# A change to a kernel

A Trainium2 kernel in raw Bass. Each change is traced through the code before it is run; then its result is given, and at the end why.

## The inputs

From the reference program:

~~~python
D_MODEL = 1024
BATCH = 1
SEQ = 256
DEPTH = 1
D_MIX = D_MODEL
POOL_WIDTH = D_MIX // 4
POOL_WINDOWS = (2, 4, 8, 16)
N_POOL_GROUPS = len(POOL_WINDOWS)
POOL_GROUP_DIM = POOL_WIDTH // N_POOL_GROUPS
SSD_WIDTH = D_MIX - POOL_WIDTH
SSD_HEAD_DIM = 64
SSD_HEADS = SSD_WIDTH // SSD_HEAD_DIM
SSD_GROUPS = 4
SSD_HEADS_PER_GROUP = SSD_HEADS // SSD_GROUPS
SSD_STATE = 128
SSD_CONV = 4
SSD_CHUNK = 128
SSD_CONV_DIM = SSD_WIDTH + 2 * SSD_GROUPS * SSD_STATE
IN_PROJ_DIM = POOL_WIDTH + SSD_WIDTH + SSD_CONV_DIM + SSD_HEADS
N_EXPERT_GROUPS = 4
EXPERTS_PER_GROUP = 8
N_EXPERTS = N_EXPERT_GROUPS * EXPERTS_PER_GROUP
TOP_K = 2
EXPERT_FF = 512
MOE_BLOCK = 128
NORM_EPS = 1e-6
MEM_LEN = 256
MLA_NOPE = 128
MLA_ROPE = 64
MLA_V = 128
MLA_HEADS = D_MODEL // MLA_V
MLA_KV_RANK = 256
GLA_HEADS = 4
GLA_DK = D_MODEL // 2 // GLA_HEADS
GLA_DV = D_MODEL // GLA_HEADS
GLA_GATE_RANK = 16
GLA_GATE_NORMALIZER = 16.0
GLA_CHUNK = 64
MEM_HEADS = 4
MEM_DQK = 64
N_BRANCHES = 3
def setup_inputs(seed=0):
    out = dict(first_inputs(seed))
    for name, value in second_inputs(seed + 1).items():
        if name != "x":
            out[name + "_2"] = value
    return out
def setup_inputs(seed=0):
    import zlib
    import numpy as np
    out = dict(_drawn_inputs(seed))
    spreads = {}
    factors = {'conv_b': 2.973,
     'b_group': 8.0,
     'b_router': 3.723,
     'g_mix_2': 3.92,
     'b_gate_2': 27.073,
     'g_ckv_2': 32.594,
     'g_q_nope_2': 35.291,
     'g_k_nope_2': 38.649,
     'g_q_rope_2': 53.38,
     'g_k_rope_2': 47.509,
     'b_gla_gate_2': 25.459,
     'g_gla_out_2': 72.471,
     'g_mem_2': 28.91,
     'g_q_mem_2': 28.091,
     'g_k_mem_2': 22.442,
     'g_ffn_2': 12.485}
    for name, (base, spread) in spreads.items():
        noise = np.random.default_rng([zlib.crc32(name.encode()), seed]).standard_normal(out[name].shape)
        drawn = base * np.exp(spread * noise) if base else spread * noise
        out[name] = __import__('jax').numpy.asarray(drawn.astype(out[name].dtype))
    for name, factor in factors.items():
        out[name] = (out[name] * factor).astype(out[name].dtype)
    return out
~~~

## The kernel

This version passes the check below. Parts that the changes do not touch are left out, as marked.

~~~python
from contextlib import ExitStack
import numpy as np
import concourse.bass as bass
from concourse import mybir
ALU = mybir.AluOpType
ACT = mybir.ActivationFunctionType
AX = mybir.AxisListType
F32 = mybir.dt.float32
F32R = mybir.dt.float32r
I32 = mybir.dt.int32
U32 = mybir.dt.uint32
P = 128
D = 1024
T = 256
TT = T // P
KD = D // P
EPS = 1e-6
POOL_W, SSD_W, HEADS, HD, GROUPS, STATE, CONV = 256, 768, 12, 64, 4, 128, 4
RPG = HEADS // GROUPS
# ... lines 20 to 100 left out
class PsumBanks:
# ... lines 102 to 106 left out
    def fill(self, pe, name, reader):
        n = len(self.order)
        if n >= 8:
            r, k = self.order[n - 8]
            pe.wait_ge(self.drained[r], k + 1)
        assert name not in self.by, name
        self.by[name] = (n % 8, reader, self.count[reader])
        self.order.append((reader, self.count[reader]))
        self.count[reader] += 1
        return self.banks[n % 8]
    def full(self, name, ins):
        ins.then_inc(self.filled[self.by[name][1]], 1)
    def wait_drained(self, pe, name):
        _, r, k = self.by[name]
        pe.wait_ge(self.drained[r], k + 1)
    def wait_filled(self, eng, name):
        _, r, k = self.by[name]
        eng.wait_ge(self.filled[r], k + 1)
    def read(self, eng, name, reader):
        b, r, k = self.by[name]
        assert r == reader and k == self.seen[reader], (name, r, k, self.seen[reader])
        eng.wait_ge(self.filled[r], k + 1)
        return self.banks[b]
    def release(self, name, ins, eng):
        _, r, k = self.by[name]
        self.seen[r] += 1
        ins.then_inc(self.drained[r], 1)
        eng.wait_ge(self.drained[r], k + 1)
class WeightRing:
    def __init__(self, ps, slots, landed):
        self.ps, self.slots, self.landed = ps, slots, landed
        self.n, self.loads, self.taken, self.free_at = len(slots), 0, 0, {}
    def take(self, pe):
        k = self.taken
        self.taken += 1
        pe.wait_ge(self.landed[k % self.n], 16 * (k // self.n + 1))
        return self.slots[k % self.n]
    def last_use(self, bank_name, k=None):
        self.free_at[self.taken - 1 if k is None else k] = bank_name
# ... lines 146 to 151 left out
    def load(self, sp, view, src, need=None):
# ... lines 153 to 159 left out
        sp.dma_start(view(self.slots[s]), src).then_inc(self.landed[s], 16)
def build(nc, a, out):
    ctx = ExitStack()
    with ctx:
        def sb(name, cols, dt=F32, parts=P):
# ... lines 165 to 186 left out
        hT = v3(hT_sb[:, :], KD)
        g1b, g1b_r = twin("gate1_rows", D)
        g2b, g2b_r = twin("gate2_rows", D)
        fnw = sb("final_norm_rows", D)
# ... lines 191 to 201 left out
        work, work_r = twin("work", 14840)
# ... lines 203 to 213 left out
        def flat(v):
            return v.rearrange("p a b -> p (a b)")
        m1 = area(work[:, :])
        xn_f = m1(TT * D)
        xn = v3(xn_f, TT)
        mixT = v3(xn_f, KD)
# ... lines 220 to 223 left out
        cv_f, ce_f = m1(4 * T), m1(4 * T)
# ... lines 225 to 237 left out
        prevT = v3(r_mem(GROUPS * RPG * HD), GROUPS)
# ... lines 239 to 260 left out
        slot_rows, gate_rows = m3(2 * T), m3(2 * T)
# ... lines 262 to 264 left out
        ysum, obr = v3(m2(TT * D), TT), v3(m2(TT * D), TT)
# ... lines 266 to 307 left out
        S = {}
# ... lines 309 to 312 left out
        ps = PsumBanks(banks, {r: ev(f"bank_filled_for_{r}") for r in ("dve", "act")},
                       {r: ev(f"bank_drained_by_{r}") for r in ("dve", "act")})
        ps2 = PsumBanks(banks, {r: ev(f"late_bank_filled_for_{r}") for r in ("dve", "act")},
                        {r: ev(f"late_bank_drained_by_{r}") for r in ("dve", "act")})
        slots = [ring_mem[:, i * 4096:(i + 1) * 4096] for i in range(6)]
        ring = WeightRing(ps, slots[:4], [ev(f"weights_landed_{i}") for i in range(4)])
        low_slots = [ring_mem_r[:, i * 4096:(i + 1) * 4096] for i in range(4)]
        high_slots = [ring_mem_r[:, i * 4096:(i + 1) * 4096] for i in (4, 5)]
        ring2 = WeightRing(ps2, slots[:4], [ev(f"late_weights_landed_{i}") for i in range(4)])
# ... lines 322 to 325 left out
        ss, ss_w = tiny(TT), tiny(TT)
        rs = tiny(40)
# ... lines 328 to 343 left out
        sel1, sel2, sel = (v3(route_area(TT * NE), TT) for _ in range(3))
# ... lines 345 to 347 left out
        dest = [tiny(TT) for _ in range(2)]
# ... lines 349 to 354 left out
        ang, rn, cosv, sinv = (v3(tiny(TT * NI), TT) for _ in range(4))
        mxs, sums, inverse = ([tiny(TT) for _ in range(m)] for m in (3, 3, 4))
        hss = tiny(40)
        def k_rows(w, cols):
            return w.rearrange("(k p) n -> p k n", p=P)[:, :, cols]
# ... lines 360 to 363 left out
        def cols_of(n, k=KD):
            return lambda s: s[:, 0:k * n].rearrange("p (k n) -> p k n", k=k)
# ... lines 366 to 368 left out
        IN_ORDER = (2, 3, 4, 5, 0, 1)
        MEM_SLOTS = [(0, 512), (512, 512), (1024, 256)]
# ... lines 371 to 377 stand in the diff
        LATE_B = [(O_GATE + 512, 512)]
        FFN_LOAD = len(LATE_A) + 1 + len(LATE_B) + 2
# ... lines 380 to 384 left out
        def _(pe):
            mm = nc.tensor.matmul
            def transposes(ps, name, reader, pieces):
                bank = ps.fill(pe, name, reader)
                for src, col in pieces:
                    n, w = src.shape[0], src.shape[1]
                    last = nc.tensor.transpose(bank[0:w, col:col + n], src, ident[0:n, 0:n])
                ps.full(name, last)
            def all_channels(ps, name, src):
                for j in range(4):
                    transposes(ps, f"{name}{j}", ("dve", "act")[j % 2],
                               [(src[:, t, (2 * j + b) * P:(2 * j + b + 1) * P], b * T + t * P)
                                for b in range(2) for t in range(TT)])
            fresh = [None]
            def input_block(j):
                if fresh[0] and j % 2 == 0:
                    banks_, name = fresh[0]
                    banks_.wait_drained(pe, f"{name}{j // 2}")
                    if j == KD - 2:
                        fresh[0] = None
            def tokens_out(ps, name, reader, lhs, w, width, col=0, k=KD):
                for t in range(TT):
                    bank = ps.fill(pe, f"{name}t{t}", reader)
                    for j in range(k):
                        input_block(j)
                        last = mm(bank[:, 0:width], lhs[:, j, t * P:t * P + P], w[:, j, col:col + width],
                                  start=(j == 0), stop=(j == k - 1))
                    ps.full(f"{name}t{t}", last)
            def channels_out(ps, name, reader, lhs, w, col):
                bank = ps.fill(pe, name, reader)
                for b in range(2):
                    for j in range(KD):
                        input_block(j)
# ... lines 418 to 423 stand in the diff
            def ada(n):
                w = cols_of(512)(ring.take(pe))
                if n == 0:
                    pe.wait_ge(ev("c_gated"), 1)
                bank = ps.fill(pe, f"ada{n}", "act")
                for k in range(KD):
# ... lines 430 to 432 left out
                ps.full(f"ada{n}", last)
                ring.last_use(f"ada{n}")
            def ada_spread(n):
                ps.wait_drained(pe, f"ada{n}")
                bank = ps.fill(pe, f"adaT{n}", "dve")
# ... lines 438 to 443 left out
                ps.full(f"adaT{n}", last)
            for n in ADA1:
                ada(n)
# ... lines 447 to 449 left out
            pe.wait_ge(ev("x_normed"), 1)
            all_channels(ps, "h1", xn)
# ... lines 452 to 505 left out
            bank = ps.fill(pe, "pool", "act")
            for b in range(2):
                last = mm(bank[:, b * T:b * T + T], wpool[:, b, :], diff[:, b, :], start=True, stop=True)
            ps.full("pool", last)
            def beside(step):
                for what, n, *t in BESIDE[step]:
                    if what == "ada":
                        ada(n)
                    elif what == "adaT":
                        ada_spread(n)
                    else:
                        t, part, width, col = (n, 0, 256, 0) if what == "mk" else (
                            t[0], n, (256, 512, 256)[n], 256 if n == 0 else 0)
                        if t == 0 and (what == "mk" or n):
                            mem_w[part] = (cols_of(MEM_SLOTS[part][1])(ring.take(pe)), ring.taken - 1)
                        w, k = mem_w[part]
                        name = f"mk{t}" if what == "mk" else f"mv{n}{t}"
                        bank = ps.fill(pe, name, "dve" if what == "mk" else "act")
                        for j in range(KD):
                            last = mm(bank[:, 0:width], memT[:, j, t * P:t * P + P], w[:, j, col:col + width],
                                      start=(j == 0), stop=(j == KD - 1))
                        ps.full(name, last)
                        if t and what == "mv":
                            ring.last_use(name, k)
# ... lines 530 to 535 stand in the diff
                last = mm(bank[:, 0:RPG * HD], xtok[:, 0, SSD_W + g * P:SSD_W + g * P + P],
                          xcd[:, g * RPG * HD:(g + 1) * RPG * HD], start=True, stop=True)
                ps.full(f"state{g}", last)
            def pair_products(n):
                t, g = divmod(n, GROUPS)
                bank = ps.fill(pe, f"cb{n}", "dve")
                last = mm(bank[:, 0:P], xb[:, 6 + g, t * P:t * P + P], xb[:, 10 + g, t * P:t * P + P],
                          start=True, stop=True)
                ps.full(f"cb{n}", last)
            pair_products(0)
            for n in range(TT * GROUPS):
# ... lines 547 to 553 stand in the diff
                    h = RPG * g + r
                    last = mm(bank[:, r * HD:r * HD + HD], seg2[n % 2][:, r, :], xdt[:, t, h * HD:h * HD + HD],
                              start=True, stop=True)
                ps.full(f"yd{n}", last)
                if t:
# ... lines 559 to 574 stand in the diff
            pe.wait_ge(ev("router_loaded"), 32)
            tokens_out(ps, "router", "dve", hT, wr, EG + NE)
            pe.wait_ge(ev("chosen"), 1)
            bank = ps.fill(pe, "rank", "dve")
# ... lines 579 to 583 left out
            ps.full("rank", last)
            pe.wait_ge(ev("block_experts"), 1)
            bank = ps.fill(pe, "experts", "dve")
            last = mm(bank[0:1, 0:P], be, ident, start=True, stop=True)
            ps.full("experts", last)
# ... lines 589 to 592 left out
            def gather(i):
                pe.wait_ge(ev("slots_picked"), i + 1)
                for k in range(KD):
                    dst = (gA, gB)[k // 4][:, (k % 4) * P:(k % 4) * P + P]
                    for t in range(TT):
                        last = mm(dst, xn[:, t, k * P:k * P + P], pick[:, t, :], start=(t == 0), stop=(t == TT - 1))
# ... lines 599 to 718 left out
            pe.wait_ge(ev("x_normed"), 3)
# ... lines 720 to 736 left out
            taken = [None]
# ... lines 738 to 758 left out
            def fill(lvl):
                for nm, n, t in FILLS[lvl]:
                    width = 320 if nm == "ckv" else 512
                    if t == 0:
                        taken[0] = cols_of(width)(ring2.take(pe))
                    bank = ps2.fill(pe, f"{nm}{n}t{t}", "act")
                    for j in range(KD):
                        last = mm(bank[:, 0:width], hT[:, j, t * P:t * P + P], taken[0][:, j, :], start=(j == 0),
                                  stop=(j == KD - 1))
                    ps2.full(f"{nm}{n}t{t}", last)
                    if t:
                        ring2.last_use(f"{nm}{n}t1")
# ... lines 771 to 814 left out
            w = cols_of(2048, 2)(ring2.take(pe))
            for n in range(4):
                tokens_out(ps2, f"kv{n}", "act", ckT, w, 512, col=n * 512, k=2)
            ring2.last_use("kv3t1")
# ... lines 819 to 837 left out
                return ([qnT[:, h, :], qrT[lo:lo + 64, h // 2, :]], [knT[:, h, :], krT[lo:lo + 64, :]])
            attention(MH, mla_args, EH, lambda h: lambda k: kv[:, k, h * 256 + P:h * 256 + 256], VD, True)
# ... lines 840 to 849 stand in the diff
                                                 for b in range(2) for t in range(TT)])
            fresh[0] = (ps2, "h4")
            def parts(n, k, width):
                ring2.take(pe)
                low = low_slots[(FFN_LOAD + n) % 4]
                pe.wait_ge(ev("low_parts"), n + 1)
                return cols_of(width, k)(high_slots[n % 2]), cols_of(width, k)(low)
            for n in range(8):
                wH, wL = parts(n, KD, 512)
                for b in range(2):
                    bank = ps2.fill(pe, f"up{n}{b}", "act")
                    for c in range(2):
                        for j in range(KD):
                            input_block(j)
                            at = (2 * b + c) * P
                            for m, (w_, h_) in enumerate(((wH, hH), (wH, hL), (wL, hH))):
                                last = mm(bank[:, c * T:c * T + T], w_[:, j, at:at + P], h_[:, j, :],
                                          start=(j == 0 and m == 0), stop=(j == KD - 1 and m == 2))
                    ps2.full(f"up{n}{b}", last)
                ring2.last_use(f"up{n}1")
            accs = [ps2.fill(pe, f"down{t}{n}", "dve") for t in range(TT) for n in range(2)]
            for g in range(8):
                wH, wL = parts(8 + g, 4, D)
                pe.wait_ge(ev("ffn_squared"), 2 * g + 2)
                for m, acc_ in enumerate(accs):
# ... lines 875 to 879 left out
                    if g == 7:
                        ps2.full(f"down{t}{n}", last)
                    elif m == 3:
                        last.then_inc(ev("down_weights_used"), 1)
                ring2.last_use((ev("down_weights_used"), g + 1))
        @block.scalar
        def _(act):
            do = Chained(act, ev("act_step"))
            A = nc.scalar.activation
            def raise_(name):
                act.sem_inc(ev(name), 1)
            def drain(ps, name, pairs, scale=None, shift=None):
                bank = ps.read(act, name, "act")
                for n, (dst, src) in enumerate(pairs(bank)):
                    sc, sh = (scale[n] if scale else 1.0), (shift[n] if shift else 0.0)
                    ins = A(dst, src, ACT.Identity, bias=sh, scale=sc)
                    if n == len(pairs(bank)) - 1:
                        ps.release(name, ins, act)
# ... lines 898 to 905 left out
            do(A(ctmp, prm[:, 0:8], ACT.Tanh, scale=0.5))
            raise_("c_tanh")
# ... lines 908 to 914 stand in the diff
                ada_row(n)
            ps.wait_drained(act, "adaT3")
            to_channels(ps, "h1", hT, modc[:, 8:16], modc[:, 0:8])
            act.wait_ge(ev("memory_loaded"), 16)
# ... lines 919 to 925 stand in the diff
                    if j < 7:
                        drain(ps, f"xb{j}", lambda bank: [(raw[:, 2 * j:2 * j + 2, 3:3 + T], v3(bank[:, :], 2))])
                act.wait_ge(ev("conv_batch"), n + 1)
                w = 4 if n < 3 else 2
                do(A(ce[:, 0:w, :], cv[:, 0:w, :], ACT.Tanh))
                raise_("conv_tanh")
            act.wait_ge(ev("dt_abs"), 1)
            do(A(flat(dta), flat(dta), ACT.Exp, scale=-1.0))
            do(A(flat(dta), flat(dta), ACT.Ln, bias=1.0))
            do(A(nega, alog_b, ACT.Exp))
# ... lines 936 to 940 left out
            do(A(dte, dte, ACT.Exp))
            do(A(eacs, acs[:, 1, :], ACT.Exp))
            raise_("decay_exps")
            def segment_exps(t):
                for g in range(GROUPS):
                    n = t * GROUPS + g
                    act.wait_ge(ev("segment_sums"), n + 1)
                    do(A(segs[n], segs[n], ACT.Exp))
# ... lines 949 to 953 left out
            for t in range(TT):
                if t:
                    segment_exps(1)
                for lo, hi in (((0, 4), (4, 8), (8, 10)) if t == 0 else ((0, 4), (4, 6))):
                    drain(ps, f"xs{t}_{lo}", lambda bank: [(xtok[:, t, lo * P:hi * P], bank[:, 0:(hi - lo) * P])])
            for t in range(TT):
                do(A(zt[t], z[:, t, :], ACT.Tanh))
            raise_("z_tanh")
            drain(ps, "pool", lambda bank: [(mixT[:, b, :], bank[:, b * T:b * T + T]) for b in range(2)],
                  [prm[:, ROWS["pool_scale"] + b:ROWS["pool_scale"] + b + 1] for b in range(2)])
            for step in BESIDE:
                for what, n, *t in step:
                    if what == "ada":
# ... lines 967 to 970 left out
            for j in range(3):
                drain(ps, f"yT{j}", lambda bank: [(mixT[:, 2 + 2 * j + b, :], bank[:, b * T:b * T + T]) for b in range(2)],
                      [prm[:, ROWS["ssd_norm_w"] + 2 * j + b:ROWS["ssd_norm_w"] + 2 * j + b + 1] for b in range(2)])
# ... lines 974 to 980 stand in the diff
            raise_("group_exps")
            act.wait_ge(ev("top_gap"), 1)
            do(A(e2, v2, ACT.Exp))
# ... lines 984 to 989 left out
            def slots_in(i, lc):
                act.wait_ge(ev("gather_filled"), i * 2 + 1)
                for k in range(4):
                    ins = A(xeT[:, k, :], gA[:, k * P:k * P + P], ACT.Identity, scale=modc[:, 32 + k:33 + k],
# ... lines 994 to 997 left out
            def hidden_out(i):
                act.wait_ge(ev("hidden_filled"), i * 2 + 1)
                A(hs[:, 0:512], hA[:, :], ACT.Identity).then_inc(ev("hidden_out_by_act"), 1)
            def gate_tanh(i):
                act.wait_ge(ev("hidden_transposed"), i * 2 + 1)
                A(ge, tA[:, :], ACT.Tanh, scale=0.5).then_inc(ev("gate_tanhs"), 1)
            def rows_out(m):
                act.wait_ge(ev("rows_filled_for_act"), m + 1)
                act.wait_ge(ev("parts_filled"), m * 4 + 1)
                A(osb[:, 0:512], oA[:, :], ACT.Identity).then_inc(ev("rows_out_by_act"), 1)
            def turn(i, lc, first):
# ... lines 1009 to 1013 left out
                if first:
                    act.wait_ge(ev("lead_filled"), 2)
                    lc(A(gate_rows, oB[:, :], ACT.Identity))
# ... lines 1017 to 1024 left out
            rows_out(last_pair)
            act.wait_ge(ev("mem_keys_transposed"), 1)
            A(flat(kmT), tA[:, :], ACT.Identity).then_inc(ev("mem_keys_out"), 1)
# ... lines 1028 to 1038 stand in the diff
            do(A(flat(cosv), flat(rn), ACT.Sin))
            raise_("rope_tables")
            def gate_tanhs(name, buf, cols=None):
                act.wait_ge(ev(f"gate_logits_{name}"), 1)
                for t in range(TT):
                    v_ = buf[:, t, :] if cols is None else buf[:, t, cols]
                    do(A(v_, v_, ACT.Tanh, scale=0.5))
                raise_(f"gate_tanhs_{name}")
            gate_tanhs("2", gates2)
            drain(ps2, "mqT", lambda bank: [(flat(qmT), bank[:, :])])
            def attention(heads, first, scale, causal, width, fill=()):
                for h in range(heads + 3):
                    if h < len(fill):
                        fill[h]()
# ... lines 1053 to 1055 left out
                    if h < heads:
                        n = first + h
                        act.wait_ge(ev("scores_maxed"), n + 1)
                        for t in range(TT):
                            at, w = ((0, P), (P, T))[t] if causal else (t * T, T)
                            v_ = pr[n % 3][:, at:at + w]
                            do(A(v_, v_, ACT.Exp, bias=mxs[n % 3][:, t:t + 1], scale=scale,
                                 accum_out=sums[n % 3][:, t:t + 1]))
# ... lines 1064 to 1070 left out
            def gla_channels(nm, dst, b, scale):
                drain(ps2, f"{nm}{b}", lambda bank: [(flat(dst)[:, b * 512:b * 512 + 512], bank[:, :])], [scale])
# ... lines 1073 to 1093 left out
            for j in range(2):
                drain(ps2, f"cum{j}", lambda bank: [(flat(gbT)[:, j * 512:j * 512 + 512], bank[:, :])])
# ... lines 1096 to 1104 left out
            drain(ps2, "cross", lambda bank: [(flat(att[2]), bank[:, :])])
# ... lines 1106 to 1119 left out
            for t in range(TT):
                do(A(v3(ksqs[t], MH), v3(kv[:, t, :], MH)[:, :, 0:NOPE], ACT.Square))
            raise_("k_squares")
            gate_tanhs("0a", gates0, slice(0, 512))
            drain(ps2, "krT", lambda bank: [(krT, bank[:, 0:T])])
            for j in range(4):
                drain(ps2, f"qnT{j}", lambda bank: [(flat(qnT)[:, j * 512:j * 512 + 512], bank[:, :])],
                      [prm[:, ROWS["g_q_nope"]:ROWS["g_q_nope"] + 1]])
            for j in range(2):
                drain(ps2, f"qrT{j}", lambda bank: [(flat(qrT)[:, j * 512:j * 512 + 512], bank[:, :])])
            for j in range(4):
                drain(ps2, f"knT{j}", lambda bank: [(flat(knT)[:, j * 512:j * 512 + 512], bank[:, :])],
                      [prm[:, ROWS["g_k_nope"]:ROWS["g_k_nope"] + 1]])
            gate_tanhs("0b", gates0, slice(512, 1024))
            attention(MH, EH, (NOPE + ROPE) ** -0.5, True, VD)
            to_channels(ps2, "ysT", hT, 0.5, None)
            def high_part(n):
                k = FFN_LOAD + n
                act.wait_ge(ring2.landed[k % 4], 16 * (k // 4 + 1))
                if n >= 2:
                    ring2.wait_used(act, k - 2)
                do(A(high_slots[n % 2], slots[k % 4], ACT.Identity))
                raise_("high_parts")
            high_part(0)
# ... lines 1144 to 1151 stand in the diff
                for b in range(2):
                    c = 2 * j + b
                    do(A(hH[:, c, :], bank[:, b * T:b * T + T], ACT.Identity,
                         scale=prm[:, ROWS["g_ffn"] + c:ROWS["g_ffn"] + c + 1]))
                raise_("ffn_input_high")
            for n in range(8):
                for b in range(2):
# ... lines 1159 to 1161 left out
                    bank = ps2.read(act, f"up{n}{b}", "act")
                    ps2.release(f"up{n}{b}", A(relu[b], bank[:, :], ACT.Relu), act)
                    do(A(flat(aH[n])[:, b * 512:b * 512 + 512], relu[b], ACT.Square))
# ... lines 1165 to 1169 left out
        def _(dve):
# ... lines 1171 to 1173 left out
            def raise_(name):
                dve.sem_inc(ev(name), 1)
            def ts(out_, in_, s1, op0, s2=None, op1=ALU.bypass):
                return V.tensor_scalar(out_, in_, s1, s2, op0, op1)
            def tt(out_, x_, y_, op):
                return V.tensor_tensor(out_, x_, y_, op)
            def stt(out_, x_, s_, y_, op0, op1):
                return V.scalar_tensor_tensor(out_, x_, s_, y_, op0, op1)
            def rsqrt(dst, n, sums_, width):
                v, w = rt[0][:, 0:n], rt[1][:, 0:n]
                at = 0
                for m, wd in (width if isinstance(width, list) else [(n, width)]):
                    do(ts(v[:, at:at + m], sums_[:, at:at + m], 1.0 / wd, ALU.mult, EPS, ALU.add))
                    at += m
                do(ts(w.bitcast(I32), v.bitcast(I32), 1, ALU.logical_shift_right))
                do(ts(dst.bitcast(I32), w.bitcast(I32), -1.0, ALU.mult, 1597463007.0, ALU.add))
                for _ in range(3):
                    do(tt(w, dst, dst, ALU.mult))
                    do(stt(w, w, -0.5, v, ALU.mult, ALU.mult))
                    do(stt(dst, w, 1.5, dst, ALU.add, ALU.mult))
            def times_sigmoid(dst, tanh_half, y_):
                do(stt(dst, tanh_half, 1.0, y_, ALU.add, ALU.mult))
            def to_channels(ps, name, dst, scale, shift):
                for j in (0, 2):
                    bank = ps.read(dve, f"{name}{j}", "dve")
                    for b in range(2):
# ... lines 1200 to 1207 left out
                        if b:
                            ps.release(f"{name}{j}", ins, dve)
# ... lines 1210 to 1220 stand in the diff
            do(ts(cs, prm[:, 0:8], 0.5, ALU.mult))
            dve.wait_ge(ev("c_tanh"), 1)
# ... lines 1223 to 1226 left out
            normalize(xn, x)
            raise_("x_normed")
            def ada_place(n):
                bank = ps.read(dve, f"adaT{n}", "dve")
                part, half = n // 2, n % 2
                if part in (2, 5):
                    rows = (g1b if part == 2 else g2b)[:, half * 512:half * 512 + 512]
# ... lines 1234 to 1239 left out
                ps.release(f"adaT{n}", ins, dve)
            for n in ADA1:
                ada_place(n)
            to_channels(ps, "h1", hT, modc[:, 8:16], modc[:, 0:8])
            normalize(mem_x, mem_x)
# ... lines 1245 to 1291 left out
            def widen(dst, src, by, blocks):
                do(tt(dst[:, blocks, PAD:PAD + T], src[:, blocks, PAD:PAD + T], src[:, blocks, PAD - by:PAD - by + T],
                      ALU.add))
            def group_mean(g, src):
                p0, b = 64 * (g % 2), g // 2
                do(tt(diff[p0:p0 + 64, b, :], src[p0:p0 + 64, b, PAD:PAD + T], prc[p0:p0 + 64, b, :], ALU.mult))
            both, last_ = slice(0, 2), slice(1, 2)
# ... lines 1299 to 1315 left out
            do(tt(heads(xcd), heads(xdt[:, 0, :]), over(dte, HD, 2), ALU.mult))
            raise_("xcd_ready")
# ... lines 1318 to 1326 stand in the diff
                ps.release(f"cb{n}", tt(seg2[n % 2], segs[n], over(bank[:, 0:P], RPG, 1), ALU.mult), dve)
            def beside(step):
                for what, n, *t in BESIDE[step]:
                    if what == "adaT":
                        ada_place(n)
                    elif what == "mk":
                        bank = ps.read(dve, f"mk{n}", "dve")
                        ps.release(f"mk{n}", V.tensor_copy(mk[:, n * EH * EQ:(n + 1) * EH * EQ], bank[:, 0:256]), dve)
            sq = ce_f[:, 0:SSD_W]
            def gate_tile(t):
# ... lines 1337 to 1348 stand in the diff
                if n == 1:
                    dve.wait_ge(ev("z_tanh"), 1)
                    for t_ in range(TT):
                        times_sigmoid(z[:, t_, :], zt[t_], z[:, t_, :])
                if n == GROUPS:
                    gate_tile(0)
                if t:
                    bank = ps.read(dve, f"yo{g}", "dve")
                    ps.release(f"yo{g}", tt(heads(ybuf), heads(bank[:, 0:GW]),
# ... lines 1358 to 1360 left out
            rsqrt(rs[:, 0:TT * GROUPS], TT * GROUPS, gss, GW)
            for t in range(TT):
# ... lines 1363 to 1378 stand in the diff
                rsqrt(rs[:, 0:n], n, hss[:, 0:n], width)
# ... lines 1380 to 1387 stand in the diff
            for t in range(TT):
                bank = ps.read(dve, f"routert{t}", "dve")
                ps.release(f"routert{t}", tt(lg[:, t, :], bank[:, 0:EG + NE], rb, ALU.add), dve)
# ... lines 1391 to 1501 left out
            def add_parts(m, t):
                if t == 0:
                    dve.wait_ge(ev("parts_added"), m * 4 + 1)
                for n_, src in enumerate((oA, oB)):
                    dve.wait_ge(ev("parts_filled"), m * 4 + (2 * t + n_ + 2))
                    dst = acc[:, t, n_ * 512:n_ * 512 + 512]
                    tt(dst, src[:, :], dst, ALU.add).then_inc(ev("parts_added"), 1)
# ... lines 1509 to 1552 left out
            for t in range(TT):
                do(tt(acc[:, t, :], acc[:, t, :], g2b[:, :], ALU.mult))
                do(tt(x[:, t, :], x[:, t, :], acc[:, t, :], ALU.add))
                raise_("x_updated")
            dve.wait_ge(ev("final_rows_loaded"), 16)
# ... lines 1558 to 1564 stand in the diff
            do(tt(rs2, rs1, rs1, ALU.mult))
            do(tt(ss_w, ss_w, rs2, ALU.mult))
            rsqrt(rs2, TT, ss_w, D)
            do(tt(rs2, rs2, rs1, ALU.mult))
            for t in range(TT):
                do(ts(xn[:, t, :], acc[:, t, :], rs2[:, t:t + 1], ALU.mult))
            raise_("x_normed")
            to_channels(ps2, "h3", hT, prm[:, ROWS["g_mix"]:ROWS["g_mix"] + 8], None)
# ... lines 1573 to 1598 left out
            def gate_logits(br, name, buf, rows, halves=(0, 1)):
                dve.wait_ge(ev(f"gate_bias_loaded_{br}"), 16)
                for n in halves:
                    for t in range(TT):
                        cols = slice(n * 512, n * 512 + 512)
# ... lines 1604 to 1734 left out
            for t in range(TT):
                qh = v3(q[t], MH)
                do(tt(qh[:, :, 0:NOPE], qh[:, :, 0:NOPE], over(rs[:, t * MH:(t + 1) * MH], NOPE, 2), ALU.mult))
                do(tt(qh[:, :, NOPE:], qh[:, :, NOPE:], over(rs[:, (TT + t) * MH:(TT + t + 1) * MH], ROPE, 2), ALU.mult))
# ... lines 1739 to 1744 left out
            rsqrt(rs[:, 0:TT * MH], TT * MH, hss, NOPE)
            for t in range(TT):
                kh = v3(kv[:, t, :], MH)[:, :, 0:NOPE]
                do(tt(kh, kh, over(rs[:, t * MH:(t + 1) * MH], NOPE, 2), ALU.mult))
            raise_("mla_k_ready")
            gate_logits(0, "0b", gates0, fnw, (1,))
            def first_heads_done():
                ps2.wait_drained(dve, f"o_{EH + MH // 2 - 1}")
                dve.wait_ge(ev("gate_tanhs_0a"), 1)
                add_gated_branch(gates0, cols=slice(0, D // 2))
# ... lines 1755 to 1757 left out
            add_gated_branch(gates0, cols=slice(D // 2, D))
            raise_("branches_summed")
            to_channels(ps2, "ysT", hT, 0.5, None)
            def low_part(n):
                dve.wait_ge(ev("high_parts"), n + 1)
                at = (FFN_LOAD + n) % 4
                do(tt(low_slots[at], slots[at], high_slots[n % 2].bitcast(F32), ALU.subtract))
# ... lines 1765 to 1778 stand in the diff
                dve.wait_ge(ev("ffn_input_high"), j + 1)
                for b in range(2):
# ... lines 1781 to 1783 left out
                    if b:
                        ps2.release(f"h4{j}", ins, dve)
                    else:
                        do(ins)
            for n in range(8):
                for b in range(2):
                    dve.wait_ge(ev("ffn_high"), 2 * n + b + 1)
                    do(tt(relu[b], relu[b], relu[b], ALU.mult))
                    high = flat(aH[n])[:, b * 512:b * 512 + 512].bitcast(F32)
                    do(tt(flat(aL[n])[:, b * 512:b * 512 + 512], relu[b], high, ALU.subtract))
# ... lines 1794 to 1797 left out
            for t in range(TT):
                for n in range(2):
                    bank = ps2.read(dve, f"down{t}{n}", "dve")
                    dst = x[:, t, n * 512:n * 512 + 512]
                    ps2.release(f"down{t}{n}", tt(dst, bank[:, :], dst, ALU.add), dve)
                    raise_("output_ready")
        @block.gpsimd
        def _(pool):
            def rows_of(dst, src, name):
                pool.dma_start(dst, src.partition_broadcast(P)).then_inc(ev(name), 16)
# ... lines 1808 to 1819 left out
            pool.dma_start(flat(prc), a["pool_table"]).then_inc(ev("pool_table_loaded"), 16)
# ... lines 1821 to 1836 left out
            pool.wait_ge(ev("x_updated"), 2)
            rows_of(g1b[:, :], a["b_gate_2"][0][2 * D:3 * D], "gate_bias_loaded_2")
            pool.wait_ge(ev("x_updated"), 4)
            rows_of(g2b[:, :], a["b_gate_2"][0][D:2 * D], "gate_bias_loaded_1")
            pool.wait_ge(ev("x_updated"), 6)
# ... lines 1842 to 1846 left out
        def _(sp):
            sp.dma_start(cst[:, :], a["const"]).then_inc(ev("constants_loaded"), 16)
            def load_rows(name, src, rows):
                sp.dma_start(prm_rows[ROWS[name]:ROWS[name] + rows, 0:P], src).then_inc(ev("param_rows_loaded"), 16)
# ... lines 1851 to 1878 left out
            def load_w13(part, es, wait=None):
                for b, e in es:
                    if wait:
                        wait(3 * b + part)
                    src = w13[bass.ds(e, 1), part * 512:part * 512 + 512, :]
                    sp.dma_start(slots[3 * b + part].rearrange("p (k n) -> p k n", k=4),
                                 src.rearrange("e (k p) n -> (e p) k n", p=P)).then_inc(xw_landed[3 * b + part], 16)
            def load_w2(es, wait=None, slot=2):
                for b, e in es:
# ... lines 1888 to 1890 left out
                    src = w2[bass.ds(e, 1), :, :]
                    sp.dma_start(slots[at].rearrange("p (k n) -> p k n", k=4),
                                 src.rearrange("e (k p) n -> (e p) k n", p=P)).then_inc(xw_landed[at], 16)
# ... lines 1894 to 1980 left out
~~~

## The check

Each version is built for the chip and then run in the instruction-level simulator with its race detector on. The run must end, and the outputs must be finite and agree with the reference within bounds. A version can fail by a data race, a semaphore race, a deadlock, NaN or inf, wrong values, a read of memory that it has not written, or a refusal by the build. The simulator fills memory that was never written with NaN and refuses most reads of bytes that still belong to an earlier tile. The race detector takes semaphore waits and drains, with what follows from them, as order. Queue order serves between TensorE's matmuls and transposes, except in the row-tile case below; on another engine it does not order a compute instruction's write after an earlier compute instruction's read, whatever the distance. It also counts as data races, when nothing orders them, two engines on one PSUM bank and 32-partition quadrant, reads included; two matmuls from different row tiles of one tiling mode into one bank and quadrant; and two Pool instructions in which different Q7 cores both read or both write the same 16 partitions, the cores being counted from each operand's start partition. A wait on an engine's compute instruction covers its earlier compute instructions. Most reads of SBUF or PSUM bytes last written under another tensor's name are refused, padding included.

## Change 1, to the kernel above

~~~diff
--- before.py
+++ after.py
@@ -371,7 +371,7 @@
         BESIDE = [[("ada", 4), ("mk", 0), ("mk", 1), ("adaT", 4)], [("mv", 0, 0), ("mv", 0, 1), ("ada", 5), ("adaT", 5)],
                   [("ada", 6), ("mv", 1, 0), ("adaT", 6)], [("mv", 1, 1), ("ada", 7), ("adaT", 7)],
                   [("ada", 8), ("mv", 2, 0), ("adaT", 8)], [("mv", 2, 1), ("ada", 9), ("adaT", 9)],
-                  [("ada", 10), ("adaT", 10)], [("ada", 11), ("adaT", 11)]]
+                  [], [], [("ada", 10), ("adaT", 10), ("ada", 11), ("adaT", 11)]]
         LATE_A = [(O_MQ, 256), (O_GATE + 2048, 512), (O_GATE + 2560, 512), (O_GQ, 512), (O_GK, 512), (O_GA, 16),
                   (O_GV, 512), (O_GV + 512, 512), (O_GR, 512), (O_GR + 512, 512), (O_Q, 512), (O_Q + 512, 512),
                   (O_Q + 1024, 512), (O_CKV, 320), (O_GATE + 1024, 512), (O_GATE + 1536, 512), (O_GATE, 512)]
@@ -418,6 +418,17 @@
                         last = mm(bank[:, b * T:b * T + T], w[:, j, col + b * P:col + b * P + P], lhs[:, j, :],
                                   start=(j == 0), stop=(j == KD - 1))
                 ps.full(name, last)
+            def by_tiles(ps, ring_, name, lhs):
+                ws = [cols_of(512)(ring_.take(pe)) for _ in range(2)]
+                for t in range(TT):
+                    for n, w in enumerate(ws):
+                        bank = ps.fill(pe, f"{name}{n}t{t}", "dve")
+                        for j in range(KD):
+                            input_block(j)
+                            last = mm(bank[:, :], lhs[:, j, t * P:t * P + P], w[:, j, :], start=(j == 0), stop=(j == KD - 1))
+                        ps.full(f"{name}{n}t{t}", last)
+                for n in range(2):
+                    ring_.last_use(f"{name}{n}t{TT - 1}", ring_.taken - 2 + n)
             pe.wait_ge(ev("constants_loaded"), 16)
             pe.wait_ge(ev("param_rows_loaded"), 192)
             transposes(ps, "params", "dve", [(prm_rows[0:NROWS, 0:P], 0), (prm_rows[0:48, P:2 * P], NROWS)])
@@ -530,6 +541,7 @@
             mem_w = {}
             for j in range(4):
                 ps.wait_drained(pe, f"memT{j}")
+            beside(0)
             pe.wait_ge(ev("xcd_ready"), 1)
             for g in range(GROUPS):
                 bank = ps.fill(pe, f"state{g}", "dve")
@@ -547,7 +559,8 @@
                 t, g = divmod(n, GROUPS)
                 if n + 1 < TT * GROUPS:
                     pair_products(n + 1)
-                beside(n)
+                if n:
+                    beside(n)
                 ps.wait_drained(pe, f"cb{n}")
                 bank = ps.fill(pe, f"yd{n}", "dve")
                 for r in range(RPG):
@@ -559,16 +572,14 @@
                     bank = ps.fill(pe, f"yo{g}", "dve")
                     last = mm(bank[:, 0:RPG * HD], xb[:, 10 + g, P:2 * P], prevT[:, g, :], start=True, stop=True)
                     ps.full(f"yo{g}", last)
+            beside(TT * GROUPS)
             pe.wait_ge(ev("ssd_normed"), 1)
             for j in range(3):
                 transposes(ps, f"yT{j}", "act", [(yv[:, t, (2 * j + b) * P:(2 * j + b + 1) * P], b * T + t * P)
                                                 for b in range(2) for t in range(TT)])
             for j in range(3):
                 ps.wait_drained(pe, f"yT{j}")
-            for n in range(2):
-                w = cols_of(512)(ring.take(pe))
-                tokens_out(ps, f"mix{n}", "dve", mixT, w, 512)
-                ring.last_use(f"mix{n}t1")
+            by_tiles(ps, ring, "mix", mixT)
             pe.wait_ge(ev("x_normed"), 2)
             all_channels(ps, "h2", xn)
             fresh[0] = (ps, "h2")
@@ -840,10 +851,7 @@
             pe.wait_ge(ev("branches_summed"), 1)
             all_channels(ps2, "ysT", ysum)
             fresh[0] = (ps2, "ysT")
-            for n in range(2):
-                w = cols_of(512)(ring2.take(pe))
-                tokens_out(ps2, f"wo{n}", "dve", hT, w, 512)
-                ring2.last_use(f"wo{n}t1")
+            by_tiles(ps2, ring2, "wo", hT)
             pe.wait_ge(ev("x_normed"), 4)
             for j in range(4):
                 transposes(ps2, f"h4{j}", "dve", [(xn[:, t, (2 * j + b) * P:(2 * j + b + 1) * P], b * T + t * P)
@@ -908,7 +916,7 @@
             act.wait_ge(ev("x_loaded"), 16)
             for t in range(TT):
                 do(A(hT_sb[:, 0:D], x[:, t, :], ACT.Square, accum_out=ss[:, t:t + 1]))
-            raise_("squares")
+                raise_("squares")
             def ada_row(n):
                 drain(ps, f"ada{n}", lambda bank: [(mrow[n % 2], bank[:, :])])
             for n in ADA1:
@@ -919,7 +927,7 @@
             act.wait_ge(ev("x_normed"), 1)
             for t in range(TT):
                 do(A(ring_mem[:, 4 * 4096:4 * 4096 + D], mem_x[:, t, :], ACT.Square, accum_out=ss[:, t:t + 1]))
-            raise_("squares")
+                raise_("squares")
             act.wait_ge(ev("pads_zeroed"), 1)
             for n in range(4):
                 for j in (2 * n, 2 * n + 1):
@@ -974,7 +982,7 @@
             for t in range(TT):
                 act.wait_ge(ev("x_updated"), 0 + t + 1)
                 do(A(hT_sb[:, 0:D], x[:, t, :], ACT.Square, accum_out=ss[:, t:t + 1]))
-            raise_("squares")
+                raise_("squares")
             to_channels(ps, "h2", hT, modc[:, 32:40], modc[:, 24:32])
             act.wait_ge(ev("group_shifted"), 1)
             do(A(flat(gtm), flat(gtm), ACT.Exp))
@@ -1028,11 +1036,11 @@
             for t in range(TT):
                 act.wait_ge(ev("x_updated"), 2 + t + 1)
                 do(A(hT_sb[:, 0:D], x[:, t, :], ACT.Square, accum_out=ss[:, t:t + 1]))
-            raise_("squares")
+                raise_("squares")
             for t in range(TT):
                 act.wait_ge(ev("x_updated"), 4 + t + 1)
                 do(A(hT_sb[:, 0:D], acc[:, t, :], ACT.Square, accum_out=ss_w[:, t:t + 1]))
-            raise_("squares")
+                raise_("squares")
             to_channels(ps2, "h3", hT, prm[:, ROWS["g_mix"]:ROWS["g_mix"] + 8], None)
             act.wait_ge(ev("angles_ready"), 1)
             do(A(flat(sinv), flat(ang), ACT.Sin))
@@ -1144,8 +1152,8 @@
             high_part(1)
             for t in range(TT):
                 act.wait_ge(ev("x_updated"), 6 + t + 1)
-                do(A(flat(ysum)[:, 0:D], x[:, t, :], ACT.Square, accum_out=ss[:, t:t + 1]))
-            raise_("squares")
+                do(A(fnw[:, :], x[:, t, :], ACT.Square, accum_out=ss[:, t:t + 1]))
+                raise_("squares")
             for j in range(4):
                 ps2.wait_filled(act, f"h4{j}")
                 bank = ps2.banks[ps2.by[f"h4{j}"][0]]
@@ -1210,11 +1218,12 @@
                         else:
                             do(ins)
             norm_no = [0]
-            def normalize(dst, src):
-                norm_no[0] += 1
+            def normalize(dst, src, tiles=range(TT)):
+                norm_no[0] += len(tiles)
                 dve.wait_ge(ev("squares"), norm_no[0])
-                rsqrt(rs[:, 0:TT], TT, ss, D)
-                for t in range(TT):
+                cols = slice(tiles[0], tiles[-1] + 1)
+                rsqrt(rs[:, cols], len(tiles), ss[:, cols], D)
+                for t in tiles:
                     do(ts(dst[:, t, :], src[:, t, :], rs[:, t:t + 1], ALU.mult))
             bank = ps.read(dve, "params", "dve")
             ps.release("params", V.tensor_copy(prm[:, :], bank[:, 0:NROWS + 48]), dve)
@@ -1318,9 +1327,6 @@
             for t in range(TT):
                 do(tt(heads(yv[:, t, :]), heads(xtok[:, t, 0:SSD_W]), over(dskip_b, HD, 2), ALU.mult))
             GW = RPG * HD
-            for g in range(GROUPS):
-                bank = ps.read(dve, f"state{g}", "dve")
-                ps.release(f"state{g}", V.tensor_copy(prevT[:, g, :], bank[:, 0:GW]), dve)
             def decayed_products(n):
                 dve.wait_ge(ev("segment_exps"), n + 1)
                 bank = ps.read(dve, f"cb{n}", "dve")
@@ -1337,12 +1343,17 @@
                 do(tt(yv[:, t, :], yv[:, t, :], z[:, t, :], ALU.mult))
                 do(tt(sq, yv[:, t, :], yv[:, t, :], ALU.mult))
                 do(V.tensor_reduce(gss[:, t * GROUPS:(t + 1) * GROUPS], v3(sq, GROUPS), AX.X, ALU.add))
+            beside(0)
+            for g in range(GROUPS):
+                bank = ps.read(dve, f"state{g}", "dve")
+                ps.release(f"state{g}", V.tensor_copy(prevT[:, g, :], bank[:, 0:GW]), dve)
             decayed_products(0)
             for n in range(TT * GROUPS):
                 t, g = divmod(n, GROUPS)
                 if n + 1 < TT * GROUPS:
                     decayed_products(n + 1)
-                beside(n)
+                if n:
+                    beside(n)
                 dst = yv[:, t, g * GW:g * GW + GW]
                 bank = ps.read(dve, f"yd{n}", "dve")
                 ps.release(f"yd{n}", tt(dst, bank[:, 0:GW], dst, ALU.add), dve)
@@ -1363,16 +1374,18 @@
                 yh = heads(yv[:, t, :], GW)
                 do(tt(yh, yh, over(rs[:, t * GROUPS:(t + 1) * GROUPS], GW, 2), ALU.mult))
             raise_("ssd_normed")
-            def add_gated(ps, names, gate_rows, buf):
+            beside(TT * GROUPS)
+            for t in range(TT):
                 for n in range(2):
-                    for t in range(TT):
-                        bank = ps.read(dve, f"{names}{n}t{t}", "dve")
-                        cols = slice(n * 512, n * 512 + 512)
-                        ps.release(f"{names}{n}t{t}", tt(buf[:, 0:512], bank[:, :], gate_rows[:, cols], ALU.mult), dve)
-                        do(tt(x[:, t, cols], x[:, t, cols], buf[:, 0:512], ALU.add))
-                        if n:
-                            raise_("x_updated")
-            add_gated(ps, "mix", g1b, cv_f)
+                    bank = ps.read(dve, f"mix{n}t{t}", "dve")
+                    cols = slice(n * 512, n * 512 + 512)
+                    ps.release(f"mix{n}t{t}", tt(cv_f[:, 0:512], bank[:, :], g1b[:, cols], ALU.mult), dve)
+                    do(tt(x[:, t, cols], x[:, t, cols], cv_f[:, 0:512], ALU.add))
+                raise_("x_updated")
+                if t:
+                    normalize(xn, x, [0])
+            normalize(xn, x, [1])
+            raise_("x_normed")
             def head_norm(src, n, width, gain, sq_, t=None):
                 do(tt(sq_, src, src, ALU.mult))
                 do(V.tensor_reduce(hss[:, 0:n], sq_, AX.X, ALU.add))
@@ -1380,8 +1393,6 @@
                 do(tt(src, src, over(rs[:, 0:n], width, 2), ALU.mult))
                 if gain is not None:
                     do(tt(src, src, over(gain, n, 1), ALU.mult))
-            normalize(xn, x)
-            raise_("x_normed")
             to_channels(ps, "h2", hT, modc[:, 32:40], modc[:, 24:32])
             dve.wait_ge(ev("router_loaded"), 32)
             dve.wait_ge(ev("router_rows_loaded"), 32)
@@ -1558,7 +1569,7 @@
             for t in range(TT):
                 do(tt(acc[:, t, :], x[:, t, :], fnw[:, :], ALU.mult))
                 raise_("x_updated")
-            norm_no[0] += 2
+            norm_no[0] += 2 * TT
             dve.wait_ge(ev("squares"), norm_no[0])
             rs1, rs2 = rs[:, 0:TT], rs[:, TT:2 * TT]
             rsqrt(rs1, TT, ss, D)
@@ -1765,14 +1776,15 @@
                 raise_("low_parts")
             low_part(0)
             low_part(1)
-            for n in range(2):
-                for t in range(TT):
+            for t in range(TT):
+                for n in range(2):
                     bank = ps2.read(dve, f"wo{n}t{t}", "dve")
                     dst = x[:, t, n * 512:n * 512 + 512]
                     ps2.release(f"wo{n}t{t}", tt(dst, bank[:, :], dst, ALU.add), dve)
-                    if n:
-                        raise_("x_updated")
-            normalize(xn, x)
+                raise_("x_updated")
+                if t:
+                    normalize(xn, x, [0])
+            normalize(xn, x, [1])
             raise_("x_normed")
             for j in range(4):
                 bank = ps2.read(dve, f"h4{j}", "dve")
~~~

### Trace

1. The hunks, in order.
- BESIDE: steps 6 and 7 become empty. A step 8 holds ada10, adaT10, ada11, adaT11.
- `by_tiles` on PE: takes two weight slots, runs tokens outside and halves inside, and fills banks named `{name}{n}t{t}` for "dve".
- PE: `beside(0)` moves ahead of the `xcd_ready` wait and the state matmuls, the loop skips it at n = 0, and `beside(8)` follows the loop.
- PE: mix and wo use `by_tiles`.
- ACT: `squares` is raised per tile in six places. The last square's discarded output goes to `fnw` instead of `ysum`.
- DVE: `normalize` takes a tile list. `beside(0)` comes before the state copies, and `beside(8)` after `ssd_normed`.
- DVE: mix and wo are drained tile by tile, with tile 0 normalized before tile 1. The count for h3 becomes `2 * TT`.

2. BESIDE against the weight ring. The flattened order is still ada4, mk0, mk1, adaT4, mv00, mv01, ada5, ... ada9, adaT9, ada10, adaT10, ada11, adaT11. Takes therefore remain ada4, mem part 0, ada5, ada6, part 1, ada7, ada8, part 2, ada9, ada10, ada11, mix0, mix1. ACT iterates `for step in BESIDE`, so its drains keep that order. The SP load list is left out; the take order it must match does not change.

3. Do the DVE bank reads still match the fills, given `assert r == reader and k == self.seen[reader]`? PE's dve fills run mk0, mk1, adaT4, state0..3, cb0, cb1, yd0. DVE runs `beside(0)` (mk0, mk1, adaT4), the states, `decayed_products(0)`, then cb1 and yd0. At n = 1 PE has cb2, adaT5, yd1, and DVE has the same. At n = 6 both have cb7, yd6, yo2; at n = 7 both have yd7, yo3. Then both have adaT10, adaT11. The orders agree.

4. Can the early `beside(0)` deadlock? PE stops in adaT4 at `ps.wait_drained(pe, "ada4")`. ACT reaches ada4 after `segment_exps(1)`, the xs drains, the z tanh and the pool drain. The pool bank was filled before this point.
`segment_exps(1)` needs `segment_sums`. The printed DVE loop after `decayed_products(0)` raises none, and the remaining DVE code down to `xcd_ready` is ahead of `beside(0)` and of the state reads. Before the move ACT also had to pass here for ada4 without any help from the states. DVE raises `xcd_ready` before its own `beside(0)`, so PE's later wait is met too. No cycle appears in the printed lines.

5. Bank reuse after the move. Counting ada4 as fill 0: mk0 1, mk1 2, adaT4 3, states 4 to 7, cb0 8, cb1 9, yd0 10, cb2 11, mv00 12. Fill 8 waits for ada4's drain, already waited for by adaT4. Fill 11 waits for adaT4, and fill 12 for state0; DVE drains both before cb0. At the end, ada10 to adaT11 wait for older cb, ada, mv, yd and yo banks, all drained ahead of `beside(8)` by DVE or in ACT's order. The memT drains are waited on before `beside(0)`, so mk's matmuls read finished memT.

6. New earlier writes in DVE `beside(0)`: mk and g1b (part 4 // 2 = 2). g1b is its own twin tensor, first consumed at mix. Where mk is allocated is left out, so an alias with a buffer read by the state matmuls cannot be tested; no printed line shows one. prevT is still copied before any yo, at n >= 4. The later g2b rows (n = 10, 11) are read only by the expert gating, after `beside(8)`.

7. Weight lifetime in `by_tiles`. For mix, with `taken` = K + 2, `last_use` sets K to mix0t1 and K + 1 to mix1t1, each the last bank that reads its slot. PE now needs both loads before the first matmul. mix0's slot is freed by part 2 and mix1's by ada9 (four loads back), neither depending on mix.
For wo, FFN_LOAD = 17 + 1 + 1 + 2 = 21, so wo is loads 19 and 20 in slots 3 and 0, and load 20 needs load 16, a gate weight used earlier. Loads 21 and 22 use slots 1 and 2, whose DVE low-part writes do not touch slots 3 and 0. Loads 23 and 24 would wait for wo0t1 and wo1t1. No circular wait.

8. `input_block` in `by_tiles`. For wo, `fresh[0] = (ps2, "ysT")`: at t = 0, n = 0 the waits at j = 0, 2, 4, 6 cover ysT0..3, then it clears. Later tiles follow in PE order. Each output is one 512-column fp32 bank, which the Trainium skill's PSUM page gives as the limit of one matmul. The `start` flag is on j = 0 and no two groups share a bank.

9. `mixT` and `xn` share `xn_f`. Does normalizing tile 0 overwrite mixT blocks 0..3 while PE works on tile 1? The DVE loop is: t = 0 reads mix0t0, mix1t0 and raises x_updated; t = 1 reads mix0t1, mix1t1, raises, and only then `if t: normalize(xn, x, [0])`. The read of mix1t1 waits for its `filled` increment, on PE's last mix matmul. The Trainium skill's TensorE page says matmuls complete in program order, so every mixT read is finished before `xn[:, 0, :]` is written. The suspicion closes there.

10. The squares counts. ACT totals after each site: h1 2, memory 4, h2 6, h3 8 and 10, h4 12. DVE waits: `normalize` for h1 2, memory 4; h2 tile 0 at 5 and tile 1 at 6; `norm_no[0] += 2 * TT` gives 10; h4 at 11 and 12. All increments come from ACT in order, each after a `do`. The semaphore carries one stream, so value 5 can only mean tile 0.

11. Partial normalization against ACT's second square. For [0], `cols = slice(0, 1)`, so rsqrt reads `ss[:, 0:1]` while ACT may write `ss[:, 1:2]`: different bytes. `rs[:, 0:1]` and `rs[:, 1:2]` and `rt` are DVE-only here and chained. The `[P, 1]` operands are ordinary fp32 slices. ss column 0 is rewritten for h3 only after x_updated 3, which follows both h2 normalizations in DVE order.

12. x_updated. Mix gives 1 and 2, each after both halves of its tile; wo gives 7 and 8. ACT waits for `t + 1` and `6 + t + 1`, so it reads complete tiles. Pool overwrites g1b at 2, which comes after mix1t1's multiplication by g1b. `cv_f[:, 0:512]` is reused after the chained x addition. The next tile's additions write x[:, 1, :] while ACT reads x[:, 0, :].

13. `fnw` as discarded output. Its last printed reader under that name is `gate_logits(0, "0b", gates0, fnw, (1,))` on DVE, before the wo additions. ACT writes it after x_updated 7, hence after that read. The bias DMA into it has landed, because `gate_logits` waits for `gate_bias_loaded_0`. No printed later line names fnw. It has D fp32 columns, matching x[:, t, :]. PE's wo matmuls for tile 1 read hT and ring slots, not fnw.

14. wo drain and h4. DVE reads wo0t0, wo1t0, wo0t1, wo1t1, the fill order. xn is written only after wo1t1 is read, and PE transposes it after x_normed 4. One raise remains per normalization, so x_normed still runs 1, 2, 3, 4. At h2, ACT's square output into hT_sb meets no PE reader: mix reads mixT, and h2's copies into hT follow in ACT order or behind x_normed.

15. Weighing. No fault was found on printed lines. The riskiest access is the write of `xn[:, 0, :]` over mixT, closed by `if t:` standing after the reads of mix1t1. What remains open is the unseen placement of mk and the SP load list. The forecast is that the version passes.

Verdict before the run: it passes the check (chance of passing: 88 in 100).

### Result

The version passed the check.

## Why change 1 passed

A near version failed with a data race:

~~~text
RaceCondition: Single-core race (core 0)
WRITE(work) without proper synchronization with prior op WRITE(work) which is Activation instruction #350, but this WRITE is only synchronized with Activation instructions through #349.
Prior Instruction I-3994 : ACT Activation wait:S[x_updated]>=8 out=[dt.float32@work_set:[[14840, 128], [1, 1024]], dt.float32@small_set+65:[[1100, 128], [1, 1]]] in=[dt.float32@x_tokens_set+1024:[[2048, 128], [1, 1024]], 0, 1, 0] func=ActivationFunctionType.Square  update:S[act_step]++1
[cut]
~~~

From that version to this one:

~~~diff
--- before.py
+++ after.py
@@ -1153,5 +1153,5 @@
             for t in range(TT):
                 act.wait_ge(ev("x_updated"), 6 + t + 1)
-                do(A(flat(ysum)[:, 0:D], x[:, t, :], ACT.Square, accum_out=ss[:, t:t + 1]))
+                do(A(fnw[:, :], x[:, t, :], ACT.Square, accum_out=ss[:, t:t + 1]))
                 raise_("squares")
             for j in range(4):
~~~

The likeliest break is the final norm. Tile 0 is now normalized while ACT may still be squaring tile 1. `xn_f = m1(TT * D)` is the first piece of `work`, so `xn[:, 0, :]` covers `work` columns 0 to 1023.

In the near version, ACT's discarded square went to `flat(ysum)[:, 0:D]`. The message shows that output at `work_set` offset 0, 1024 columns, in the instruction that waits for `x_updated` 8 and reads x from column 1024: tile 1's square. The later write is not printed. It is likely DVE's `do(ts(dst[:, t, :], ...))` for `xn[:, 0, :]`, because `normalize(xn, x, [0])` waits for `squares` 11 only, and so for ACT through tile 0's square, #349 against #350.

Writing `fnw[:, :]` instead takes the square out of `work`; its last printed reader under that name, `gate_logits(0, "0b", gates0, fnw, (1,))`, is earlier. The kernel before the change could use `ysum`, because its single `raise_("squares")` followed both squares and DVE wrote xn only afterwards.

The deciding rule comes from the message and the code: a wait on an engine covers only its instructions up to the signalled one, so when two engines write the same bytes, the second writer must wait on the first write itself or on a later compute instruction of that engine, or be ordered by a drain or by what follows from such waits and drains.

The trace in hindsight. The forecast was right. Steps 10, 11 and 13 decide most of it: the counts 11 and 12, the separate `ss` columns, and `fnw` not named by any later printed line. One detail is false: step 5 lists mv and ada banks among those that ada10 to adaT11 wait for, but eight fills back these are adaT9, yd5, yo1 and cb7, all drained by DVE before `beside(8)`, so its conclusion stands. Two things are missing. Step 13 does not ask why `ysum` was given up, and step 11 compares only `ss` and `rs`, not the square's discarded output with `xn`. Step 15 therefore ranks the mixT overlay first, while the near run puts the hazard at the final norm. Steps 2, 4 and 6 rested on left-out lines: the SP load list, the `segment_sums` raises, and mk's placement. The pass settles these for the simulator's check; a chip run is not run.

To carry over. When a joint wait is split per tile so that one engine starts writing earlier, check every output of the other engine's remaining tiles, discarded ones included, for shared bytes with the new early write.
